# A change to a kernel

A Trainium2 kernel in raw Bass. Each change is traced through the code before it is run; then its result is given, and at the end why.

## The inputs

From the reference program:

~~~python
D_MODEL = 1024
BATCH = 1
SEQ = 256
DEPTH = 2
D_FF = 2816
N_EVEN = (DEPTH + 1) // 2
N_ODD = DEPTH // 2
N_ADA = 9
EPS = 1e-6
NEG_INF = -1e30
Q_BLOCK = 128
CONV_WIDTH = 512
CONV_GROUPS = 8
CONV_TAPS = 3
MLA_HEADS = 8
MLA_NOPE = 64
MLA_ROPE = 32
MLA_V = 64
Q_LORA = 256
KV_LORA = 128
ROPE_THETA = 10000.0
HY_IN = 3 * CONV_WIDTH + Q_LORA + KV_LORA + MLA_ROPE
HY_MIX = CONV_WIDTH + MLA_HEADS * MLA_V
NSA_HEADS = 16
NSA_KV_HEADS = 2
NSA_GROUP = NSA_HEADS // NSA_KV_HEADS
NSA_DK = 64
CMP_BLOCK = 32
CMP_STRIDE = 16
CMP_HID = 128
SLC_BLOCK = 64
N_SEL = 8
WINDOW = 512
FORCE_SCORE = 1e4
NSA_KV_W = 2 * NSA_KV_HEADS * NSA_DK
NSA_IN = NSA_HEADS * NSA_DK + 3 * NSA_KV_W + 3 * NSA_HEADS
N_MIXERS = 2
CONV_WIDTH_2 = 31
N_HEADS = 8
HEAD_DIM = 64
QK_WIDTH = N_HEADS * 2 * HEAD_DIM
V_WIDTH = N_HEADS * 2 * HEAD_DIM
RMS_EPS = 1e-6
SUBLN_EPS = 1e-5
LN_EPS = 1e-5
N_CONV_LAYERS = (DEPTH + 1) // 2
N_ATTN_LAYERS = DEPTH // 2
_drawn_inputs = setup_inputs
def setup_inputs(seed=0):
    out = dict(first_inputs(seed))
    for name, value in second_inputs(seed + 1).items():
        if name != "x":
            out[name + "_2"] = value
    return out
def setup_inputs(seed=0):
    import zlib
    import numpy as np
    out = dict(_drawn_inputs(seed))
    spreads = {}
    factors = {'norm_g': 3.615,
     'hy_q_norm': 8.0,
     'hy_kv_norm': 8.0,
     'nsa_cmp_pe': 21.264,
     'nsa_gate_b': 23.262,
     'attn_lambda_q1_2': 6.694,
     'attn_lambda_q2_2': 3.944,
     'conv_b_pw1_2': 2.667,
     'conv_ln_b_2': 2.809}
    for name, (base, spread) in spreads.items():
        noise = np.random.default_rng([zlib.crc32(name.encode()), seed]).standard_normal(out[name].shape)
        drawn = base * np.exp(spread * noise) if base else spread * noise
        out[name] = __import__('jax').numpy.asarray(drawn.astype(out[name].dtype))
    for name, factor in factors.items():
        out[name] = (out[name] * factor).astype(out[name].dtype)
    return out
~~~

## The kernel

This version passes the check below. Parts that the changes do not touch are left out, as marked.

~~~python
import math
from contextlib import ExitStack
from itertools import groupby
import numpy as np
import concourse.bass as bass
from concourse import mybir
F32 = mybir.dt.float32
F32R = mybir.dt.float32r
BF16 = mybir.dt.bfloat16
I32 = mybir.dt.int32
ALU = mybir.AluOpType
ACT = mybir.ActivationFunctionType
AXX = mybir.AxisListType.X
P = 128
T = 256
TT = T // P
D = 1024
KD = D // P
# ... lines 19 to 66 left out
    def take(self, name, n=1):
        v = self.get(name, 0)
        self[name] = v + n
        return v
def program(nc, x_in, pos_in, vec_in, con_in, ada_in, stream_in, out):
    ctx = ExitStack()
    with ctx:
# ... lines 74 to 77 left out
        def sem(name):
            return ctx.enter_context(nc.semaphore(name))
# ... lines 80 to 84 left out
        x = sb("x", [P, KD, T])
        hf = sb("hf", [P, KD, T])
        h_hi = sb("h_hi", [P, KD, T], F32R)
        h_lo = sb("h_lo", [P, KD, T], F32R)
        silu = sb("silu", [P, 2 * T])
        gf = sb("gf", [P, 2 * T])
        g_hi = sb("g_hi", [P, 2 * T], F32R)
        g_lo = sb("g_lo", [P, 2 * T], F32R)
        z_hi = sb("z_hi", [P, 2 * T], F32R)
        z_lo = sb("z_lo", [P, 2 * T], F32R)
        rstd = sb("rstd", [P, T])
        root = sb("root", [P, TT])
        root4 = sb("root4", [P, 2 * TT])
        var = sb("var", [P, 8])
        vec = sb("vec", [P, NVEC])
        cact = sb("cact", [P, 8])
        mod = sb("mod", [P, 2 * NADA * KD])
        gain = sb("gain", [P, KD])
        gate = sb("gate", [P, KD])
        gate_bias = sb("gate_bias", [P, KD])
        eps_ = sb("eps", [P, 2])
        ln_eps = sb("ln_eps", [P, 1])
        ident = sb("ident", [P, P])
        ones = {n: sb(f"ones{n}", [P, P]) for n in (1024, 256, 128)}
        one = sb("one", [P, 2])
        ident_b = sb("ident_b", [P, P], BF16)
        causal_b = sb("causal_b", [P, P], BF16)
        dist_b = sb("dist_b", [P, TT, T], BF16)
        cmp_b = sb("cmp_b", [P, TT, NCMP], BF16)
        slope_b = sb("slope_b", [P, 8, P], BF16)
        zero_b = sb("zero_b", [P, 512], BF16)
        small = sb("small", [P, 208])
        hid = sb("hid", [P, 2 * NCMP])
        hid4 = sb("hid4", [P, 2, 4 * NCMP])
        qT = sb("qT", [P, KD, T])
        kT = sb("kT", [P, KD, T])
        vt = sb("vt", [P, TT, D])
        ot = sb("ot", [P, TT, D])
        pr = sb("pr", [P, 3, 2 * T])
        pT = sb("pT", [P, 2, 2 * T])
        nmax = sb("nmax", [P, 4, 4])
        sums = sb("sums", [P, 3, 8])
        nsums = sb("nsums", [P, 2, 12])
        rec = sb("rec", [P, 12])
        gates = sb("gates", [P, TT, 48])
        head_sq = sb("head_sq", [P, 2, 4])
        ratio = sb("ratio", [P, 2, 2])
        Y = ps("Y", [P, KD, T])
        AB = ps("AB", [P, 2, 512])
        M = ps("M", [P, 512])
        N = ps("N", [P, 512])
        x_loaded = sem("x_loaded")
        vec_loaded = sem("vec_loaded")
        con_loaded = sem("con_loaded")
        pos_loaded = sem("pos_loaded")
        raw_in = [sem(f"raw_in{s}") for s in range(3)]
        hi_done = [sem(f"hi_done{s}") for s in range(3)]
        lo_done = [sem(f"lo_done{s}") for s in range(3)]
        used = [sem(f"used{s}") for s in range(3)]
        ada_in_ = [sem(f"ada_in{s}") for s in range(3)]
        ada_mac = sem("ada_mac")
        ada_cols = sem("ada_cols")
        ada_first = sem("ada_first")
        ada_part = sem("ada_part")
        ada_late = [sem(f"ada_late{s}") for s in range(2)]
        ada_mod = sem("ada_mod")
# ... lines 151 to 156 stand in the diff
        stat_ready = sem("stat_ready")
        root_ready = sem("root_ready")
        rstd_ready = sem("rstd_ready")
        u_ready = sem("u_ready")
        gate_set = sem("gate_set")
        lo_half = sem("lo_half")
        hh_ready = sem("hh_ready")
        h_ready = sem("h_ready")
        silu_done = sem("silu_done")
        gf_done = sem("gf_done")
        ghi_done = sem("ghi_done")
        glo_done = sem("glo_done")
        dve_link = sem("dve_link")
        act_link = sem("act_link")
        stored = sem("stored")
        rope_in = sem("rope_in")
        rope_ready = sem("rope_ready")
        res_ready = sem("res_ready")
        read_act = sem("read_act")
        read_dve = sem("read_dve")
        u_copied = sem("u_copied")
        cu_done = sem("cu_done")
        yc_done = sem("yc_done")
        lat_u = sem("lat_u")
        lat_hi = sem("lat_hi")
        lat_ready = sem("lat_ready")
        kr_sum = sem("kr_sum")
        kr_ready = sem("kr_ready")
        yc_hi = sem("yc_hi")
        yc_split = sem("yc_split")
        s_ready = sem("s_ready")
        m_ready = sem("m_ready")
        p_ready = sem("p_ready")
        t_ready = sem("t_ready")
        pt_ready = sem("pt_ready")
        pv_done = sem("pv_done")
        o_read = sem("o_read")
        sqrt_ready = sem("sqrt_ready")
        yg_ready = sem("yg_ready")
        yg_last = sem("yg_last")
        acc_ready = sem("acc_ready")
        g_turned = sem("g_turned")
        ot_ready = sem("ot_ready")
        maps_ready = sem("maps_ready")
        head_var = sem("head_var")
        head_root = sem("head_root")
        nsa_ot = sem("nsa_ot")
        turned = sem("turned")
        cmp_copied = sem("cmp_copied")
        blk_ready = sem("blk_ready")
        cmp_hi = sem("cmp_hi")
        cmp_in = sem("cmp_in")
        hid_ready = sem("hid_ready")
        kt_zeroed = sem("kt_zeroed")
        gate_in = sem("gate_in")
        gate_copied = sem("gate_copied")
        gate_turned = sem("gate_turned")
        gate_ready = sem("gate_ready")
        diag_ready = sem("diag_ready")
        dw_part = sem("dw_part")
        dw_done = sem("dw_done")
        mean_ready = sem("mean_ready")
        cen_ready = sem("cen_ready")
        ln_u = sem("ln_u")
        ln_silu = sem("ln_silu")
# ... lines 222 to 279 left out
        def out_bank(bt):
            return M if bt % 2 == 0 else N
# ... lines 282 to 285 left out
        blocks = [hf[:, 2 * kv:2 * kv + 2, :].rearrange("p k t -> p (k t)")[:, 0:32 * NCMP] for kv in range(2)]
        kcz = small[:, 8:8 + 4 * NCMP].rearrange("p (m n) -> p m n", m=2)
        vblk = [hf[0:4 * NCMP, 6 + g, :] for g in range(2)]
# ... lines 289 to 370 left out
        def _(sp):
            c = Count()
            def load(slot, slab, n):
                if not isinstance(n, int) or n:
                    sp.wait_ge(lo_done[slot], n)
                sp.dma_start(raw[slot][:, :], stream_in[bass.ds(slab, 1), :, :].rearrange("a p n -> (a p) n")
# ... lines 377 to 380 left out
            def load_unit(slot, first, part, n):
                if not isinstance(n, int) or n:
                    sp.wait_ge(lo_done[slot], n)
                sp.dma_start(raw[slot][:, :].rearrange("p (s n) -> p s n", s=2),
                             stream_in[bass.ds(first, 2), :, part * SLAB // 2:(part + 1) * SLAB // 2].rearrange(
                                 "s p n -> p s n")).then_inc(raw_in[slot], 16)
            def next_unit(part):
                j = c.take("slab")
                load_unit(j % 3, j - part, part, j // 3)
            def load_ada(buf, q, done):
                if done is not None:
                    sp.wait_ge(ada_mac, done)
                sp.dma_start(ada_raw[:, buf, :], ada_in[bass.ds(q, 1), :, :].rearrange("a p n -> (a p) n")
                             ).then_inc(ada_in_[buf], 16)
            def begin():
                sp.dma_start(vec[:, :], vec_in).then_inc(vec_loaded, 16)
                load_ada(0, 0, None)
                for n, to in enumerate((kT[:, :, :].rearrange("p k t -> p (k t)"),
                                        vt[:, :, :].rearrange("p a b -> p (a b)"))):
                    sp.dma_start(to, ada_in[1, :, n * SLAB:(n + 1) * SLAB]).then_inc(ada_in_[2], 16)
                sp.dma_start(x[:, :, :], x_in).then_inc(x_loaded, 16)
                sp.dma_start(hf[:, :, :].rearrange("p k t -> p (k t)")[:, 0:NCON], con_in).then_inc(con_loaded, 16)
                load_ada(1, 2, None)
                next_unit(0)
                sp.wait_ge(ada_mac, KD)
                for n in range(2):
                    half = slice(n * SLAB, (n + 1) * SLAB)
                    sp.dma_start(ada_raw[:, 0, half], ada_in[3, :, half]).then_inc(ada_late[n], 16)
                next_unit(1)
                sp.dma_start(qT[:, 0, :].bitcast(I32), pos_in.partition_broadcast(P)).then_inc(pos_loaded, 16)
            def ffn(f):
                q0, n_ada = ADA_FFN.get(f, (0, 0))
                if f:
                    next_unit(0)
                    next_unit(1)
                next_unit(0)
                if f == 0:
                    sp.wait_ge(ada_first, ADA_BEGIN)
                j0 = c.take("slab", 3 * NSTEP - 3) - 1
                (sa, na), (sb_, nb), (sw, nw) = step_slots(j0)
                def step(i, ada, a):
                    load_unit(sb_, i * 3 + (j0 - 3), 1, i + nb)
                    load(sw, i * 3 + (j0 - 1), i + nw)
                    if ada:
                        load_ada(0, i + (q0 - 1), i * KD + KD * (q0 - 1 - ADA_PE))
                    if a:
                        load_unit(sa, i * 3 + j0, 0, i + (na + 1))
                for flags, run in groupby(range(1, NSTEP), lambda i: (i <= n_ada, i < NSTEP - 1)):
                    run = list(run)
                    with sp.Fori(run[0], run[-1] + 1) as i:
                        step(i, *flags)
                c["slab"] -= 1
                next_slab()
            def mixer(order):
                base = c["slab"]
                for o in order:
                    j = c.take("slab")
                    load(j % 3, base + o, j // 3)
            def hybrid():
                base = c["slab"]
                def some(order):
                    for o in order:
                        j = c.take("slab")
                        load(j % 3, base + o, j // 3)
                some(HY_SLABS[0:3])
                load_ada(0, ADA_MIX[0], KD * (ADA_MIX[0] - ADA_PE))
                some(HY_SLABS[3:9])
# ... lines 448 to 455 stand in the diff
                     "conformer": lambda: mixer(range(12)), "diff": lambda: mixer(DIFF_SLABS), "end": end,
                     "add": lambda n: c.take("x_new", KD), "final": lambda: c.take("x_new", KD)}
            for kind, *a in plan:
                if kind in steps:
                    steps[kind](*a)
        @block.tensor
        def _(pe):
            c = Count()
            def slab():
                j = c.take("slab")
                pe.wait_ge(lo_done[j % 3], j // 3 + 1)
                return hi[j % 3], lo[j % 3], used[j % 3]
            def cols(q):
                pe.wait_ge(ada_mac, q * KD + KD * (1 - ADA_PE))
                for j in range(PAIR):
                    mm = nc.tensor.matmul(M[:, j * WIDE:(j + 1) * WIDE], ada_acc[:, j * P:(j + 1) * P],
                                          one[:, 0:1].to_broadcast([P, WIDE]), start=True, stop=True)
                mm.then_inc(ada_cols, 1)
            def keep_warm(n):
                for _ in range(n):
                    nc.tensor.matmul(AB[:, 1, :], zero_b[:, 0:P], zero_b[:, :], start=True, stop=True)
            def begin():
                def acc_cols(q, n, acc):
                    pe.wait_ge(ada_mac, n * KD)
                    for j in range(PAIR):
                        mm = nc.tensor.matmul(first_bank(q)[:, j * WIDE:(j + 1) * WIDE], acc[:, j * P:(j + 1) * P],
                                              one[:, 0:1].to_broadcast([P, WIDE]), start=True, stop=True)
                    mm.then_inc(ada_first, 1)
                def matvec(q, buf):
                    w = ada_chunks(buf)
                    for j in range(PAIR):
                        for k in range(KD):
                            mm = nc.tensor.matmul(first_bank(q)[:, j * WIDE:(j + 1) * WIDE],
                                                  w[k][:, j * P:(j + 1) * P], cact[:, k:k + 1].to_broadcast([P, WIDE]),
                                                  start=(k == 0), stop=(k == KD - 1))
                    mm.then_inc(ada_first, 1)
                pe.wait_ge(const_ready, 1)
                pe.wait_ge(act_ready, 1)
                pe.wait_ge(ada_in_[0], 16)
                keep_warm(10)
                pe.wait_ge(ada_in_[2], 32)
                matvec(1, 2)
                acc_cols(0, 1, ada_acc)
                tree_sums(hf)
                keep_warm(10)
                acc_cols(2, 2, gf)
                pe.wait_ge(ada_late[0], 16)
                w = ada_chunks(0)
                for j in range(PAIR):
                    for k in range(KD // 2):
                        nc.tensor.matmul(first_bank(3)[:, j * WIDE:(j + 1) * WIDE], w[k][:, j * P:(j + 1) * P],
                                         cact[:, k:k + 1].to_broadcast([P, WIDE]), start=(j == 0 and k == 0), stop=False,
                                         skip_group_check=True)
                spread()
                pe.wait_ge(ada_part, KD // 2)
                for j in range(PAIR):
                    mm = nc.tensor.matmul(first_bank(3)[:, j * WIDE:(j + 1) * WIDE], ada_acc[:, j * P:(j + 1) * P],
                                          one[:, 0:1].to_broadcast([P, WIDE]), start=False, stop=True,
                                          skip_group_check=True)
                mm.then_inc(ada_first, 1)
            def sums(parts, ones_):
                for i, (done, n, sq) in enumerate(parts):
                    pe.wait_ge(done, n)
                    for t in range(TT):
                        mm = nc.tensor.matmul(M[:, t * WIDE:(t + 1) * WIDE], sq[:, t * P:(t + 1) * P], ones_[:, 0:WIDE],
# ... lines 521 to 523 left out
            def spread(fill=None):
# ... lines 525 to 527 left out
                for t in range(TT):
                    mm = nc.tensor.matmul(N[:, t * P:(t + 1) * P], root[:, t:t + 1].to_broadcast([P, P]),
# ... lines 530 to 533 left out
            def stat(n_chunks, ones_, base=0):
                s0 = c.take("sq", n_chunks)
                sums([(sq_ready, s0 + k + 1, hf[:, base + k, :]) for k in range(n_chunks)], ones_)
# ... lines 537 to 545 left out
            def norm(n):
# ... lines 547 to 550 left out
                elif n:
                    stat_tree(hf)
# ... lines 553 to 569 left out
            def first_up():
                c.take("half")
                js = [c.take("slab") for _ in range(2)]
                for part, j in enumerate(js):
                    pe.wait_ge(lo_done[j % 3], j // 3 + 1)
                    w_hi, w_lo = unit(j % 3)
                    for kk in range(KD // 2):
                        k = part * KD // 2 + kk
                        if k:
# ... lines 579 to 581 left out
                            continue
# ... lines 583 to 592 left out
            def turn_gated(done):
                pe.wait_ge(gf_done, done)
                for t in range(TT):
                    for cc in range(2):
                        mm = nc.tensor.transpose(N[:, cc * T + t * P:cc * T + (t + 1) * P],
# ... lines 598 to 677 left out
            def final():
                stat_tree(hf)
# ... lines 680 to 816 left out
            def hybrid():
# ... lines 818 to 831 left out
                for k in range(3):
                    pe.wait_ge(sq_ready, s0 + k + 1)
                    for t in range(TT):
                        at = (k // 2 * TT + t) * WIDE
                        mm = nc.tensor.matmul(M[:, at:at + WIDE], hf[:, k, t * P:(t + 1) * P],
# ... lines 837 to 841 left out
                for i in range(2 * TT):
                    mm = nc.tensor.matmul(N[:, i * P:(i + 1) * P], root4[:, i:i + 1].to_broadcast([P, P]), ident[:, :],
# ... lines 844 to 861 left out
                features(halves(N))
# ... lines 863 to 929 left out
            def nsa():
# ... lines 931 to 941 left out
                def compressed(kv, between):
                    w_hi, w_lo, done = held["c"] if kv else slab()
                    pe.wait_ge(cmp_in, kv + 1)
                    out_ = (M, N)[kv][:, 0:2 * NCMP]
# ... lines 946 to 996 left out
                for g in range(2):
                    mm = nc.tensor.matmul(N[0:4 * NCMP, P + g * 64:P + (g + 1) * 64], hid4[:, g, :],
# ... lines 999 to 1037 left out
            def conformer():
# ... lines 1039 to 1052 left out
                for k in range(KD):
                    pe.wait_ge(dw_done, k + 1)
                    mm = nc.tensor.matmul(N[:, 0:T], ones[1024][:, :], qT[:, k, :], start=(k == 0), stop=(k == KD - 1))
                mm.then_inc(mean_ready, 1)
                s0 = c.take("sq", KD)
                sums([(sq_ready, s0 + k + 1, hf[:, k, :]) for k in range(KD)], ones[1024])
# ... lines 1059 to 1082 left out
                        held["slab"], held["outs"] = slab(), halves(result("a"))
                    w_hi, w_lo, done = held["slab"]
                    for k in range(KD):
                        mm = mm3(held["outs"][t], h_hi[:, k, t * P:(t + 1) * P], h_lo[:, k, t * P:(t + 1) * P],
                                 w_hi[:, k * 2 * P:(k + 1) * 2 * P], w_lo[:, k * 2 * P:(k + 1) * 2 * P],
                                 k == 0, k == KD - 1)
                    if t == 1:
                        mm.then_inc(done, 1)
                def turn_pair(pair):
                    pe.wait_ge(ot_ready, pair + 1)
                    bank = result((h_ready, c["h"] + 2 * pair + 2))
                    for cc in range(2):
                        for t in range(TT):
                            at = (2 * pair + cc) * P
                            mm = nc.tensor.transpose(bank[:, cc * T + t * P:cc * T + (t + 1) * P],
                                                     ot[:, t, at:at + P], ident[:, :])
                    mm.then_inc(turned, 1)
                def queries(pair):
                    return lambda: (feature_half(0), feature_half(1))
                def keys(pair):
                    return lambda: feature_half(0)
                def keys_then_values(pair):
                    def run():
                        feature_half(1)
                        keys_read[pair] = c["read_a"]
                        token_half(0)
                    return run
                def values(pair):
                    def run():
                        token_half(1)
                        values_read[pair] = (read_act, c["read_a"])
                    return run
                beside = {4 * (pair - 1) + i: make(pair) for pair in range(1, 4)
                          for i, make in enumerate((queries, keys, keys_then_values, values))}
                part = out_product_of(c["h"])
                beside.update({12: lambda: turn_pair(0), 13: lambda: turn_pair(1), 16: lambda: part(0, range(0, 4))})
                attention(diff_groups(), LEAD["diff"], beside)
                part(1, range(0, 4))
                turn_pair(2)
                turn_pair(3)
                for j in range(2):
                    part(j, range(4, KD))
                c.take("h", KD)
                for j in range(2, 4):
                    features([Y[:, 2 * j, :], Y[:, 2 * j + 1, :]])
            steps = {"begin": begin, "norm": norm, "ffn": ffn, "add": add, "final": final, "hybrid": hybrid, "nsa": nsa,
                     "conformer": conformer, "diff": diff}
            for kind, *a in plan:
                if kind in steps:
                    steps[kind](*a)
        @block.gpsimd
        def _(pool):
            c = Count()
            def tree(sq):
                s0, p0 = c.take("sq", KD), c.take("pair", 3)
                pool.wait_ge(sq_ready, s0 + 2)
                nc.gpsimd.tensor_tensor(sq[:, 0, :], sq[:, 0, :], sq[:, 1, :], ALU.add).then_inc(pair_ready, 1)
                pool.wait_ge(sq_ready, s0 + 4)
                nc.gpsimd.tensor_tensor(sq[:, 2, :], sq[:, 2, :], sq[:, 3, :], ALU.add).then_inc(pair_ready, 1)
                pool.wait_ge(pair_ready, p0 + 2)
                nc.gpsimd.tensor_tensor(sq[:, 0, :], sq[:, 0, :], sq[:, 2, :], ALU.add).then_inc(pair_ready, 1)
            for kind, *a in plan:
                if kind == "conformer" or kind == "norm" and a[0] >= 6:
                    c.take("sq", KD)
                elif kind in ("norm", "final"):
# ... lines 1148 to 1153 stand in the diff
        def _(act):
            c = Count()
            def link(ins):
                act_n = c.take("link") + 1
                ins.then_inc(act_link, 1)
                act.wait_ge(act_link, act_n)
            def split(slot, n):
                if not isinstance(n, int) or n:
                    act.wait_ge(used[slot], n)
                act.wait_ge(raw_in[slot], n * 16 + 16)
                nc.scalar.activation(hi[slot][:, :], raw[slot][:, :], ACT.Copy).then_inc(hi_done[slot], 1)
            def next_slab():
                if c.get("ahead", 0):
                    c["ahead"] -= 1
                else:
                    j = c.take("slab")
                    split(j % 3, j // 3)
            def ahead(n=2):
                n = min(n, NSLAB - c.get("slab", 0))
                for _ in range(n):
                    next_slab()
                c["ahead"] = n
            def begin():
                act.wait_ge(vec_loaded, 16)
                nc.scalar.activation(cact[:, :], v("c", 0, 8), ACT.Silu).then_inc(act_ready, 1)
                act.wait_ge(const_ready, 1)
                sqrt_table()
                act.wait_ge(x_loaded, 16)
                act.wait_ge(const_ready, 2)
                squares()
                deviation()
                ahead(2)
            def deviation(eps=eps_):
                act.wait_ge(stat_ready, c.take("stat") + 1)
                nc.scalar.activation(root[:, :], M[:, 0:TT * WIDE:WIDE], ACT.Sqrt, bias=eps[:, 0:1]).then_inc(sqrt_ready, 1)
            def sqrt_table():
                nc.scalar.activation(eps_[:, 1:2], eps_[:, 0:1], ACT.Sqrt)
            def squares():
                for k in range(KD):
                    if c.get("x_new"):
                        act.wait_ge(x_new, c["x_new"] - KD + k + 1)
                    nc.scalar.activation(hf[:, k, :], x[:, k, :], ACT.Square).then_inc(sq_ready, 1)
            def rope_tables():
                act.wait_ge(rope_in, 1)
                nc.scalar.activation(turns_[96:128, :], qT[96:128, 1, :], ACT.Sin, scale=small[96:128, 3:4])
                nc.scalar.activation(turns_[64:96, :], qT[64:96, 3, :], ACT.Sin).then_inc(rope_ready, 1)
            def norm(n):
                c.take("hh", KD)
                if n in DEFERRED:
                    g = pre_gain(n)
                    for k in range(KD):
                        act.wait_ge(x_new, c["x_new"] - KD + k + 1)
                        nc.scalar.activation(h_hi[:, k, :], x[:, k, :], ACT.Copy, scale=g[:, k:k + 1]
                                             ).then_inc(hh_ready, 1)
                        nc.scalar.activation(hf[:, k, :], x[:, k, :], ACT.Square).then_inc(sq_ready, 1)
                    return
                u0 = c.take("u", KD)
                if n:
                    squares()
                    deviation()
                for k in range(KD):
                    act.wait_ge(u_ready, u0 + k + 1)
                    if n < 6:
                        nc.scalar.activation(h_hi[:, k, :], hf[:, k, :], ACT.Identity,
                                             bias=modv(n // 3, 3 * (n % 3), k)).then_inc(hh_ready, 1)
                    else:
                        nc.scalar.activation(h_hi[:, k, :], hf[:, k, :], ACT.Copy).then_inc(hh_ready, 1)
            def g_split(g, to=g_hi):
                act.wait_ge(g_turned, g + 1)
                nc.scalar.activation(to[:, :], N[:, :], ACT.Copy).then_inc(ghi_done, 1)
# ... lines 1224 to 1269 left out
            def add(n):
                c.take("x_new", KD)
                if n >= 6:
# ... lines 1273 to 1290 left out
                    else:
                        act.wait_ge(gate_set, c.take("gate_set") + 1)
                        for k in (KD - 2, KD - 1):
                            nc.scalar.activation(hf[:, k, :], Y[:, k, :], ACT.Copy, scale=gate[:, k:k + 1]
                                                 ).then_inc(yg_last, 1)
                    deviation()
            def final():
                for k in range(KD):
                    act.wait_ge(x_new, c["x_new"] - KD + k + 1)
                    nc.scalar.activation(hf[:, k, :], x[:, k, :], ACT.Square).then_inc(sq_ready, 1)
                deviation()
                c.take("x_new", KD)
# ... lines 1303 to 1362 left out
            def hybrid():
# ... lines 1364 to 1367 left out
                for n, (to, k1) in enumerate(((0, 2), (2, 1))):
# ... lines 1369 to 1372 left out
                    for k in range(k1):
                        nc.scalar.activation(hf[:, to + k, :], vt[:, n, k * T:(k + 1) * T], ACT.Square
# ... lines 1375 to 1394 left out
                nc.scalar.activation(z_hi[:, 0:T], hf[:, 3, :], ACT.Copy).then_inc(lat_hi, 1)
# ... lines 1396 to 1404 left out
                copy_u(2, 5, N)
# ... lines 1406 to 1417 left out
                def gated(m):
                    act.wait_ge(yc_done, m + 1)
                    nc.scalar.activation((g_hi, z_hi)[m][:, :],
                                         hf[:, 4 + 2 * m:6 + 2 * m, :].rearrange("p k t -> p (k t)"), ACT.Copy
# ... lines 1422 to 1434 left out
            def nsa():
# ... lines 1436 to 1473 left out
                for g in range(2):
                    ins = nc.scalar.activation(
                        hid4[:, g, :].rearrange("p (u n) -> p u n", u=4),
                        N[:, g:g + 2 * (NCMP - 1) + 1:2].unsqueeze(1).to_broadcast([P, 4, NCMP]), ACT.Silu)
# ... lines 1478 to 1502 left out
            def conformer():
# ... lines 1504 to 1524 left out
                for k in range(KD):
                    act.wait_ge(cen_ready, k + 1)
                    nc.scalar.activation(hf[:, k, :], qT[:, k, :], ACT.Square).then_inc(sq_ready, 1)
# ... lines 1528 to 1530 left out
                for k in range(KD + 1):
                    if k < KD:
                        act.wait_ge(ln_u, k + 1)
                        nc.scalar.activation(kT[:, k, :], hf[:, k, :], ACT.Silu, bias=v("ln_b", k)).then_inc(ln_silu, 1)
# ... lines 1535 to 1539 left out
            def diff():
# ... lines 1541 to 1571 left out
                def evict(b_, b0):
# ... lines 1573 to 1578 left out
                    for h in range(2):
                        ins = nc.scalar.activation(hf[:, b_, h * P:(h + 1) * P], o[:, h * P:(h + 1) * P], ACT.Square,
# ... lines 1581 to 1598 left out
        def _(dve):
            c = Count()
            def link(ins):
                n = c.take("link") + 1
                ins.then_inc(dve_link, 1)
                dve.wait_ge(dve_link, n)
# ... lines 1605 to 1644 left out
            def begin():
# ... lines 1646 to 1656 left out
                con = hf[:, :, :].rearrange("p k t -> p (k t)")
# ... lines 1658 to 1718 left out
            def root_of(eps, scale=None):
# ... lines 1720 to 1724 left out
                for step in range(3):
                    for t in range(TT):
                        y = root[:, t:t + 1]
                        nc.vector.scalar_tensor_tensor(tmp[:, t:t + 1], y, y, vh[:, t:t + 1], ALU.mult, ALU.mult
                                                       ).then_inc(dve_link, 1)
                    at = c.take("link", TT)
                    last = step == 2 and scale is None
                    for t in range(TT):
                        y = root[:, t:t + 1]
                        dve.wait_ge(dve_link, at + t + 1)
                        nc.vector.scalar_tensor_tensor(y, tmp[:, t:t + 1], 1.5, y, ALU.add, ALU.mult
                                                       ).then_inc(root_ready if last else dve_link, 1)
                    if not last:
                        dve.wait_ge(dve_link, c.take("link", TT) + TT)
# ... lines 1739 to 1742 left out
            def root_of_sqrt(eps=EPS):
# ... lines 1744 to 1746 left out
                nc.vector.tensor_scalar(vh, M[:, 0:TT * WIDE:WIDE], eps, -0.5, ALU.add, ALU.mult).then_inc(dve_link, 1)
                c.take("link")
                link(nc.vector.reciprocal(root[:, :], root[:, :]))
                for t in range(TT):
                    y = root[:, t:t + 1]
                    nc.vector.scalar_tensor_tensor(tmp[:, t:t + 1], y, y, vh[:, t:t + 1], ALU.mult, ALU.mult
                                                   ).then_inc(dve_link, 1)
                at = c.take("link", TT)
                for t in range(TT):
                    y = root[:, t:t + 1]
                    dve.wait_ge(dve_link, at + t + 1)
                    nc.vector.scalar_tensor_tensor(y, tmp[:, t:t + 1], 1.5, y, ALU.add, ALU.mult
                                                   ).then_inc(root_ready, 1)
            def rstd_of(eps, scale=None, copy=True):
                root_of(eps, scale)
                dve.wait_ge(rstd_ready, c["stat"] - c.get("unspread", 0))
                if copy:
                    link(nc.vector.tensor_copy(rstd[:, :], N[:, 0:T]))
# ... lines 1765 to 1768 left out
            def square_sum(n):
                dve.wait_ge(sq_ready, SQ_DONE["norm", n])
                for m in (KD // 2, KD // 4):
                    link(nc.vector.tensor_tensor(hf[:, 0:m, :], hf[:, 0:m, :], hf[:, m:2 * m, :], ALU.add))
                nc.vector.tensor_tensor(rstd[:, :], hf[:, 0, :], hf[:, 1, :], ALU.add).then_inc(acc_ready, 1)
            def norm(n):
# ... lines 1775 to 1795 left out
                for k in range(KD + 1):
                    if k < KD:
                        nc.vector.scalar_tensor_tensor(hf[:, k, :], x[:, k, :], g[:, k:k + 1], N[:, 0:T],
# ... lines 1799 to 1801 left out
                    if k:
                        j = k - 1
                        dve.wait_ge(hh_ready, hh0 + k)
                        if n < 6:
                            ins = nc.vector.scalar_tensor_tensor(
                                h_lo[:, j, :], hf[:, j, :], modv(n // 3, 3 * (n % 3), j),
                                h_hi[:, j, :].bitcast(F32), ALU.add, ALU.subtract)
                        else:
                            ins = nc.vector.tensor_tensor(h_lo[:, j, :], hf[:, j, :], h_hi[:, j, :].bitcast(F32),
# ... lines 1811 to 1824 left out
            def gate_lo(g, to_hi=g_hi, to_lo=g_lo):
                dve.wait_ge(ghi_done, g + 1)
                nc.vector.tensor_tensor(to_lo[:, :], N[:, :], to_hi[:, :].bitcast(F32), ALU.subtract
# ... lines 1828 to 1871 left out
            def add(n):
                c.take("x_new", KD)
                half = 0.5 if n % 3 != 1 else 1.0
                j0 = c["slab"]
                n_ahead = min(2, NSLAB - j0)
                yg0 = (n - 6) * KD - 2 * c.get("by_act", 0)
                def gates_():
                    if n < 6:
                        if c.get("last_mod"):
                            mod_out(c.pop("last_mod"))
                        dve.wait_ge(ada_mod, c["mod"])
                        g_src = modv(n // 3, 3 * (n % 3) + 2, 0, KD)
                    else:
                        l, j = divmod(n - 6, 3)
                        g_src = v("mix_post", l * KD, KD) if j == 1 else v("ffn_post", (2 * l + j // 2) * KD, KD)
                    ins = nc.vector.tensor_scalar(gate[:, :], g_src, half, None, ALU.mult)
                    if n >= 6 and n % 3 != 1:
                        ins.then_inc(gate_set, 1)
                        dve.wait_ge(gate_set, c.take("gate_set") + 1)
                    else:
                        link(ins)
                    if n == 7:
                        link(nc.vector.tensor_tensor(gate_bias[:, :], gate[:, :], v("b_pw2", 0, KD), ALU.mult))
                def first_low():
                    if n_ahead:
                        split(j0 % 3, j0 // 3)
                def second_low():
                    if n_ahead:
                        low_part(j0 + 1, 0)
                        c["half_of"] = j0 + 1
                def out_of(b):
                    if n < 6:
                        result_bank(dve, c, n, b)
                    else:
                        dve.wait_ge(sq_ready, SQ_DONE["add", n] - KD + 2 * b + 2)
                    for k in (2 * b, 2 * b + 1):
                        if n < 6:
                            nc.vector.scalar_tensor_tensor(x[:, k, :], Y[:, k, :], gate[:, k:k + 1], x[:, k, :],
                                                           ALU.mult, ALU.add).then_inc(x_new, 1)
                        else:
                            nc.vector.tensor_scalar(hf[:, k, :], Y[:, k, :], gate[:, k:k + 1],
                                                    gate_bias[:, k:k + 1] if n == 7 else None, ALU.mult,
                                                    *([ALU.add] if n == 7 else [])).then_inc(yg_ready, 1)
                if n % 3 == 1:
                    gates_()
                    out_of(0)
                    first_low()
                    out_of(1)
                    if n < 6:
                        out_of(2)
                    second_low()
                    second_half()
                    if n >= 6:
                        out_of(2)
                    out_of(3)
                else:
                    gates_()
                    out_of(0)
                    out_of(1)
                    out_of(2)
                    if n < 6:
                        out_of(3)
                    second_low()
                c["slab"] += n_ahead
                c["ahead"] = n_ahead
                if n < 6:
                    return
                root_of_sqrt()
                dve.wait_ge(rstd_ready, c["stat"] - c.get("unspread", 0))
                by_act = n % 3 != 1
# ... lines 1942 to 1957 stand in the diff
                    if n + 1 in DEFERRED and k == 4:
                        second_half()
            def final():
                c.take("x_new", KD)
                root_of_sqrt()
                dve.wait_ge(rstd_ready, c["stat"] - c.get("unspread", 0))
                for k in range(KD + 1):
                    if k < KD:
                        nc.vector.scalar_tensor_tensor(x[:, k, :], x[:, k, :], v("final_g", k), N[:, 0:T],
                                                       ALU.mult, ALU.mult).then_inc(x_new, 1)
                    if k >= 1:
                        low_half(6, k - 1)
                    if k == 3:
                        second_half()
            def start_mixer():
                c["base"] = c["slab"] - c["ahead"]
            def ready(j):
                j += c["base"]
                dve.wait_ge(used[j % 3], j // 3 + 1)
            def passing(n=1):
                dve.wait_ge(res_ready, c.take("passing", n) + n)
            def bank():
                return AB[:, c.take("res") % 2, :]
            def halves(bank_):
                return [bank_[:, 0:T], bank_[:, T:2 * T]]
            def reciprocals(bt, n):
                link(nc.vector.tensor_scalar(rec[:, 0:n], sums[:, bt % 3, 0:n], 1e-20, None, ALU.max))
                link(nc.vector.reciprocal(rec[:, 0:n], rec[:, 0:n]))
            def combine(G, gr):
                s_ = diff_sums[:, gr["batch"] % 4, gr["sums"]:gr["sums"] + 2]
                r = ratio[:, G % 2, :]
                dve.wait_ge(p_ready, G + 1)
                link(nc.vector.reciprocal(r[:, 0:1], s_[:, 1:2]))
                link(nc.vector.tensor_scalar(r[:, 1:2], s_[:, 0:1], r[:, 0:1], small[:, 204:205], ALU.mult, ALU.mult))
                p1, p2 = pr[:, G % 3, 0:T], pr[:, G % 3, T:2 * T]
                nc.vector.scalar_tensor_tensor(p1, p2, r[:, 1:2], p1, ALU.mult, ALU.add).then_inc(maps_ready, 1)
            def attention(groups, lead, batch, beside=None):
                n = len(groups)
                g0 = c.take("grp", n)
                b0 = c.take("batch", groups[-1]["batch"] + 1)
                for s_ in range(n + lead + 2):
                    if s_ < n:
                        G, gr = g0 + s_, groups[s_]
                        nu = gr.get("heads", len(gr["units"]))
                        dve.wait_ge(s_ready, G + 1)
                        sc = score_bank(s_, lead)[:, 0:nu * gr["room"]].rearrange("p (u r) -> p u r", u=nu)[:, :, 0:gr["nk"]]
                        nc.vector.tensor_reduce(nmax[:, G % 4, 0:nu], sc, AXX, ALU.max, negate=True
                                                ).then_inc(m_ready, 1)
                    if 1 <= s_ <= n and "maps" in groups[s_ - 1]:
                        combine(g0 + s_ - 1, groups[s_ - 1])
                    if beside and s_ in beside:
                        beside[s_]()
                    if lead <= s_ < n + lead:
                        G, gr = g0 + s_ - lead, groups[s_ - lead]
                        dve.wait_ge(t_ready, G + 1)
                        if G >= 2:
                            dve.wait_ge(pv_done, G - 1)
                        if gr.get("flat"):
                            r, w = gr["heads"] * gr["room"], P
                        else:
                            r, w = P, gr.get("maps", len(gr["units"])) * gr["tiles"] * P
                        nc.vector.tensor_copy(pT[0:r, G % 2, 0:w], turn_bank(G)[0:r, 0:w]).then_inc(pt_ready, 1)
                    if s_ >= lead + 2:
                        g = s_ - lead - 2
                        if g == n - 1 or groups[g + 1]["batch"] != groups[g]["batch"]:
# ... lines 2023 to 2039 left out
            def hybrid():
# ... lines 2041 to 2052 left out
                nc.vector.tensor_scalar(vh, M[:, 0:2 * TT * WIDE:WIDE], EPS, -0.5, ALU.add, ALU.mult).then_inc(dve_link, 1)
# ... lines 2054 to 2061 left out
                for k in range(2):
                    nc.vector.scalar_tensor_tensor(gf[:, k * T:(k + 1) * T], vt[:, 0, k * T:(k + 1) * T],
                                                   q_gain[:, k:k + 1], N[:, 0:T], ALU.mult, ALU.mult).then_inc(lat_u, 1)
                nc.vector.scalar_tensor_tensor(hf[:, 3, :], vt[:, 1, 0:T], v("kv_norm"), N[:, T:2 * T], ALU.mult,
# ... lines 2066 to 2069 left out
                link(nc.vector.tensor_tensor(hf[64:96, 1, :], kr[64:96, :], turns_[64:96, :], ALU.mult))
# ... lines 2071 to 2074 left out
                nc.vector.tensor_tensor(z_lo[:, 0:T], hf[:, 3, :], z_hi[:, 0:T].bitcast(F32), ALU.subtract
                                        ).then_inc(lat_ready, 1)
                nc.vector.tensor_tensor(hf[64:96, 1, :], hf[64:96, 1, :], rstd[64:96, :], ALU.add).then_inc(kr_sum, 1)
                conv_banks = [y_bank(0), y_bank(1), N]
                def conv(n):
# ... lines 2080 to 2084 left out
                    y = hf[:, 4 + n, :]
# ... lines 2086 to 2092 left out
                for at in (64, 96):
                    nc.vector.tensor_copy(kT[at:at + 32, :, :], hf[64:96, 1, :].unsqueeze(1).to_broadcast([32, 8, T])
# ... lines 2095 to 2115 left out
                def y_conv(m):
                    return hf[:, 4 + 2 * m:6 + 2 * m, :].rearrange("p k t -> p (k t)")
# ... lines 2118 to 2136 left out
            def nsa():
# ... lines 2138 to 2141 left out
                nc.vector.tensor_reduce(head_of, ident[0:4 * NCMP, 0:4 * NCMP].rearrange("p (u n) -> p u n", u=4), AXX,
                                        ALU.add).then_inc(dve_link, 1)
# ... lines 2144 to 2183 left out
                def compressed_values():
                    c.take("passing")
                    passing()
                    dve.wait_ge(dve_link, of_heads)
                    bk = N[:, P:2 * P]
# ... lines 2189 to 2232 left out
            def conformer():
# ... lines 2234 to 2244 left out
                def taps(j):
                    n = taps_dve[j]
                    for tap in range(n):
                        if tap == 2 * n // 3 and j + 2 < KD:
                            gated(j + 2)
                        for k in (j, j + 1):
# ... lines 2251 to 2255 left out
                            else:
                                dve.wait_ge(dve_link, at - 1)
                                ins = nc.vector.scalar_tensor_tensor(qT[:, k, :], src, v("w_dw", tap * KD + k),
                                                                     qT[:, k, :], ALU.mult, ALU.add)
                            ins.then_inc(dve_link, 1)
                    dve.wait_ge(dve_link, c["link"])
# ... lines 2262 to 2271 left out
                link(nc.vector.tensor_copy(mu, N[:, 0:T]))
# ... lines 2273 to 2278 left out
                for k in range(KD + 2):
                    if k < KD:
                        nc.vector.scalar_tensor_tensor(hf[:, k, :], qT[:, k, :], v("ln_g", k), N[:, 0:T], ALU.mult,
# ... lines 2282 to 2461 left out
~~~

## The check

Each version is built for the chip and then run in the instruction-level simulator with its race detector on. The run must end, and the outputs must be finite and agree with the reference within bounds. A version can fail by a data race, a semaphore race, a deadlock, NaN or inf, wrong values, a read of memory that it has not written, or a refusal by the build. The simulator fills memory that was never written with NaN and refuses most reads of bytes that still belong to an earlier tile.

## Change 1, to the kernel above

~~~diff
--- before.py
+++ after.py
@@ -151,6 +151,8 @@
         act_ready = sem("act_ready")
         const_ready = sem("const_ready")
         x_new = sem("x_new")
+        pool_scaled = sem("pool_scaled")
+        pool_x = sem("pool_x")
         sq_ready = sem("sq_ready")
         pair_ready = sem("pair_ready")
         y_ready = sem("y_ready")
@@ -448,8 +450,11 @@
                 load_ada(0, ADA_MIX[1], KD * (ADA_MIX[1] - ADA_PE))
                 some(HY_SLABS[9:14])
             def end():
-                for k in range(0, KD, 2):
-                    sp.wait_ge(x_new, c["x_new"] - KD + k + 2)
+                for k in (0, 4, 2, 6):
+                    if k == 2:
+                        sp.wait_ge(pool_x, 2)
+                    else:
+                        sp.wait_ge(x_new, c["x_new"] - KD + {0: 2, 4: 4, 6: 6}[k])
                     sp.dma_start(out[:, k:k + 2, :], x[:, k:k + 2, :]).then_inc(stored, 16)
                 sp.wait_ge(stored, 16 * KD // 2)
             steps = {"begin": begin, "ffn": ffn, "hybrid": hybrid, "nsa": lambda: mixer(NSA_SLABS),
@@ -1148,6 +1153,10 @@
                     tree(hf)
                 elif kind == "add" and a[0] >= 6:
                     tree(ysq)
+                    if a[0] == 11:
+                        for k in (2, 3):
+                            pool.wait_ge(pool_scaled, k - 1)
+                            nc.gpsimd.tensor_tensor(x[:, k, :], x[:, k, :], hf[:, k, :], ALU.add).then_inc(pool_x, 1)
                 elif kind == "hybrid":
                     c.take("sq", 3)
         @block.scalar
@@ -1942,16 +1951,21 @@
                 if by_act:
                     c.take("by_act")
                 for k in range(KD + 2):
+                    by_pool = n == 11 and k in (2, 3)
                     if k < KD:
                         if by_act and k >= KD - 2:
                             dve.wait_ge(yg_last, 2 * c["by_act"])
                         else:
                             dve.wait_ge(yg_ready, yg0 + k + 1)
-                        nc.vector.tensor_tensor(hf[:, k, :], hf[:, k, :], N[:, 0:T], ALU.mult).then_inc(dve_link, 1)
-                        c.take("link")
+                        nc.vector.tensor_tensor(hf[:, k, :], hf[:, k, :], N[:, 0:T], ALU.mult
+                                                ).then_inc(pool_scaled if by_pool else dve_link, 1)
+                        if not by_pool:
+                            c.take("link")
+                    if n == 11 and k in (3, 4):
+                        continue
                     if k == 0 or 2 <= k <= KD:
                         j = max(k - 1, 0)
-                        dve.wait_ge(dve_link, c["link"] - (1 if 0 < k < KD else 0))
+                        dve.wait_ge(dve_link, c["link"] - (1 if 0 < k < KD and not by_pool else 0))
                         nc.vector.tensor_tensor(x[:, j, :], x[:, j, :], hf[:, j, :], ALU.add).then_inc(x_new, 1)
                     if n + 1 in DEFERRED and k >= 2:
                         low_half(n + 1, k - 2)
~~~

### Trace

1. The diff, in order.
 - Two semaphores are declared: `pool_scaled` and `pool_x`.
 - SP `end` stores column pairs of `x` in the order 0, 4, 2, 6. Its waits are on `x_new` for 0, 4 and 6, and on `pool_x` for 2.
 - Pool, at `a[0] == 11`, adds `hf[:, k, :]` into `x[:, k, :]` for k = 2, 3 after `tree(ysq)`.
 - DVE `add`: for n = 11 and k = 2, 3 the scaling by N signals `pool_scaled` instead of `dve_link`. Trips 3 and 4 then `continue`, and one wait offset changes. No shape, tile or bank is new.

2. Semaphore room. The printed names, with the three-slot lists expanded, come to a little over one hundred. The Trainium skill's overview gives 256 per NeuronCore. The allocations among the left-out lines cannot be counted, but two more is a small step.

3. The DVE loop for n = 11 has KD = 8, so trips 0 to 9. Let L be `c["link"]` on entry.
 - k = 0: hf0 is scaled, L+1. The wait is for L+1, then x0 is added (`x_new` +1).
 - k = 1: hf1 is scaled, L+2. No add.
 - k = 2: `by_pool` holds, so hf2 is scaled and `pool_scaled` becomes 1; the link count stays L+2. Then j = 1. The offset is `1 if 0 < k < KD and not by_pool else 0`, which is 0, so the wait is for L+2 and hf1 is complete. x1 is added (`x_new` +2).
 - k = 3: hf3 is scaled, `pool_scaled` becomes 2, and `continue` drops j = 2.
 - k = 4: hf4 is scaled, L+3, and `continue` drops j = 3.

4. Later trips.
 - k = 5: hf5 is scaled, L+4. j = 4 waits for L+3, which is hf4. `x_new` +3.
 - k = 6: L+5. j = 5 waits for L+4, which is hf5. `x_new` +4.
 - k = 7: L+6. j = 6 waits for L+5, which is hf6. `x_new` +5.
 - k = 8: no scale. j = 7 waits for L+6, which is hf7. `x_new` +6.
 - k = 9: no add, since `2 <= k <= KD` is false.
 Does the zero offset at k = 2 matter? With the old offset of 1 the wait would be L+1, hf0 only, and hf1 would be read without a wait. The changed offset covers that.

5. Do the counters still agree with the semaphore? `c.take("link")` runs only under `if not by_pool`, and that is exactly when `dve_link` is incremented. No wait can ask for more than is issued. For every other n, `by_pool` is false and the emitted code is as before.

6. Does `continue` skip something needed? The tail holds `low_half(n + 1, k - 2)` and `second_half()` under `n + 1 in DEFERRED`. For n = 11 that asks about norm 12. The definition of DEFERRED is left out. The two halves of the program have three sublayers in each of two layers, so the norms run 0 to 11: `modv(n // 3, ...)` serves n < 6, and `divmod(n - 6, 3)` serves the two layers above. A norm 12 would index a third layer. The skip has no printed effect.

7. Pool reading hf2 and hf3. `pool.wait_ge(pool_scaled, k - 1)` gives 1 for k = 2 and 2 for k = 3. The increments ride on the `tensor_tensor` that writes each column, and both come from DVE. The PSUM page states that engine-attached updates fire on completion and that the VectorE queue is strict FIFO, so value 1 means hf2 and value 2 means hf3. Does DVE overwrite hf2 or hf3 afterwards? Trips 4 to 7 write hf4 to hf7 only, and 11 is the last add. The ACT writes of hf in this add are `for k in (KD - 2, KD - 1)`, columns 6 and 7. No overlap.

8. Pool writing x2 and x3. Who else touches those bytes? The DVE adds j = 2 and j = 3 are dropped, so there is no double addition. Earlier DVE writes of x came in add 10. ACT reads them in `norm`, after an `x_new` wait when 11 is deferred and through `squares` otherwise, and signals `hh_ready` or `sq_ready`. DVE waits on `sq_ready` at `SQ_DONE["add", n] - KD + 2 * b + 2` in this add, before any scaling, and the FFN products behind those squares depend on norm 11. The earlier x accesses thus precede `pool_scaled`. Some links of that chain sit in left-out FFN lines, but the old DVE writes to x2 and x3 needed the same ACT reads behind them.

9. Is Pool free to reach the new waits? `tree(ysq)` comes first and waits on `sq_ready`. Its `pair_ready` increments feed the statistics that lead to `root_of_sqrt`, whose result DVE waits for through `rstd_ready`. The new waits come after the tree on Pool, so Pool holds nothing back that DVE needs. The dependence runs tree, PE, DVE, Pool, SP, without a cycle.

10. Pool neighbours. The GPSIMD page warns that a Pool instruction reading partitions which a different core wrote in the preceding one needs a wait. The new adds read x and hf, not the tree's last output in `ysq`; its definition is left out, but hf and x hold live data during that tree. The two adds touch different columns, and each lane stays in its own partition. Both operands are F32 in SBUF, so no PSUM operand is given to Pool. The DVE multiplication has one PSUM input, N, as before. Contention on the shared port only delays.

11. SP `end`. Let B = `c["x_new"] - KD`.
 - k = 0 waits for B+2, which is x0 and x1.
 - k = 4 waits for B+4. By step 4 the third and fourth increments are x4 and x5.
 - k = 2 waits for `pool_x` 2. Only two increments exist, so both Pool adds are complete on all cores.
 - k = 6 waits for B+6, the fifth and sixth increments, x6 and x7.
 The dict lookup `{0: 2, 4: 4, 6: 6}[k]` has every key used. B+7 and B+8 are never reached, so would another waiter stall? The counters elsewhere also take KD, but the printed `x_new` waits on ACT belong to norm, squares and final, none of which follows add 11.

12. Is B right? SP takes KD per add and per final, and every earlier such step still issues eight increments. Only add 11 gives six, at the very end. `stored` receives four times 16, and `16 * KD // 2` is 64, so the final wait is met exactly.

13. Values. x2 and x3 receive the same fp32 product and the same add, once. Both columns reach `out` through the DMA of pair 2.

14. Weighing. No fault was found. The riskiest new access is Pool's read of hf[:, 3, :] with its write of x[:, 3, :]. It is closed by `pool.wait_ge(pool_scaled, k - 1)` before it and `sp.wait_ge(pool_x, 2)` after it. The remaining doubt lies in the left-out plan, DEFERRED and `ysq`. The forecast is that the version passes.

Verdict before the run: it passes the check (chance of passing: 92 in 100).

### Result

The version passed the check. It also gave the right result on a Trainium2 chip.

## Why change 1 passed

A near version failed with a data race:

~~~text
RaceCondition: Single-core race (core 0)
READ(hf) without proper synchronization with prior op WRITE(hf) which is DVE instruction #1954, but this READ is only synchronized with DVE instructions through #1952.
Prior Instruction I-14182 : DVE TensorTensor wait:S[yg_ready]>=36 out=[dt.float32@hf_set+256:[[2048, 128], [1, 256]]] in=[dt.float32@hf_set+256:[[2048, 128], [1, 256]], dt.float32@N_set:[[512, 128], [1, 256]]] op=AluOpType.mult  update:S[dve_link]++1
[cut]
~~~

From that version to this one:

~~~diff
--- before.py
+++ after.py
@@ -1952,4 +1952,5 @@
                     c.take("by_act")
                 for k in range(KD + 2):
+                    by_pool = n == 11 and k in (2, 3)
                     if k < KD:
                         if by_act and k >= KD - 2:
@@ -1957,5 +1958,4 @@
                         else:
                             dve.wait_ge(yg_ready, yg0 + k + 1)
-                        by_pool = n == 11 and k in (2, 3)
                         nc.vector.tensor_tensor(hf[:, k, :], hf[:, k, :], N[:, 0:T], ALU.mult
                                                 ).then_inc(pool_scaled if by_pool else dve_link, 1)
@@ -1966,5 +1966,5 @@
                     if k == 0 or 2 <= k <= KD:
                         j = max(k - 1, 0)
-                        dve.wait_ge(dve_link, c["link"] - (1 if 0 < k < KD else 0))
+                        dve.wait_ge(dve_link, c["link"] - (1 if 0 < k < KD and not by_pool else 0))
                         nc.vector.tensor_tensor(x[:, j, :], x[:, j, :], hf[:, j, :], ALU.add).then_inc(x_new, 1)
                     if n + 1 in DEFERRED and k >= 2:
~~~

The easiest place to break is trip k = 2 of the n = 11 loop. There the scaling of hf[:, 2, :] signals `pool_scaled`, so `c["link"]` stays at the value set by the scaling of hf[:, 1, :].

The DVE then adds j = 1. With the offset `1 if 0 < k < KD`, the wait stops one short and covers only hf[:, 0, :]. The added `and not by_pool` makes the offset 0, so hf[:, 1, :] is complete before it is read. `by_pool`, which already stood before the scaling, moves out of `if k < KD` to the head of the trip, so that every trip defines it.

The message fits. The prior write is at `hf_set+256`, which is column 1 with T = 256. It waits for `yg_ready` 36, which is yg0 = 5·8 − 2·3 = 34 plus 2, and updates `dve_link`. The reader's own text is cut, so that it is the x[:, 1, :] add is likely; "synchronized with DVE instructions through #1952" agrees with a wait that stops at the scaling of column 0.

The deciding rule is in the skill's VectorE page: the DRAIN does not make a same-engine read-after-write safe. The page lists a semaphore as a remedy, and also one intervening DVE op, which the scaling of hf[:, 2, :] is here. The simulator's race detector still reports the read when the wait does not cover the write.

Columns 2 and 3 are handed over by `pool.wait_ge(pool_scaled, k - 1)` and then `sp.wait_ge(pool_x, 2)`. This version also gave the right result on the chip; the near version on a chip is not run.

The trace in hindsight. The forecast was right. Steps 3 and 4 decided it: they ran the trips and found that the old offset at k = 2 would wait for L+1 while hf1 needs L+2, which is the near version's race. Step 2 is false: "a little over one hundred" should be 99 printed semaphores, the two new ones included. Steps 6, 8, 10 and 11 leaned on left-out parts: DEFERRED, the FFN lines, `ysq` and the plan. The pass shows no fault there in the simulator, and the chip result was right too, though one correct chip run does not prove every ordering.

To carry over. When some writes in a pipelined loop move from a shared counting semaphore to another one, recompute every "latest minus one" wait on the old counter at the trips where it no longer advances.
